# A change to a kernel

A Trainium2 kernel in raw Bass. Each change is traced through the code before it is run; then its result is given, and at the end why.

## The inputs

From the reference program:

~~~python
D_MODEL = 1024
BATCH = 1
SEQ = 256
DEPTH = 2
N_EVEN = (DEPTH + 1) // 2
N_ODD = DEPTH // 2
D_FF = 2816
N_MOD = 9
EPS = 1e-6
ATT_HEADS = 4
ATT_QK_DIM = 64
ATT_V_DIM = 2 * ATT_QK_DIM
QK_COLS = ATT_HEADS * 2 * ATT_QK_DIM
ATT_WIDTH = ATT_HEADS * ATT_V_DIM
Q_BLOCK = 128
POOL_WINDOWS = (2, 4, 8, 16)
POOL_GROUPS = len(POOL_WINDOWS)
POOL_WIDTH = D_MODEL // 2
POOL_GROUP_DIM = POOL_WIDTH // POOL_GROUPS
AB_IN_WIDTH = 2 * QK_COLS + ATT_WIDTH + POOL_WIDTH
MIX_WIDTH = ATT_WIDTH + POOL_WIDTH
CONV_WIDTH = D_MODEL
CONV_K = 3
DN_HEADS = 4
DN_HEAD_DIM = 128
DN_KEY_DIM = DN_HEADS * DN_HEAD_DIM
DN_VAL_DIM = DN_HEADS * DN_HEAD_DIM
DN_CONV = 4
DN_CHUNK = 64
CV_CHANNELS = 512
CV_KERNEL = 31
MLA_HEADS = 4
MLA_Q_LORA = 384
MLA_KV_LORA = 256
MLA_NOPE = 128
MLA_ROPE = 64
MLA_V = 128
ATTN_BLOCK = 128
ROPE_THETA = 10000.0
N_BRANCHES = 3
DEEPNORM_ALPHA = (2 * DEPTH) ** 0.25
DEEPNORM_BETA = (8 * DEPTH) ** -0.25
NORM_EPS = 1e-5
D_IN = sum(IN_SIZES)
def setup_inputs(seed=0):
    out = dict(first_inputs(seed))
    for name, value in second_inputs(seed + 1).items():
        if name != "x":
            out[name + "_2"] = value
    return out
def setup_inputs(seed=0):
    import zlib
    import numpy as np
    out = dict(_drawn_inputs(seed))
    spreads = {}
    factors = {'qk_norm_g': 3.956,
     'lambda_q1': 8.0,
     'lambda_q2': 2.885,
     'subln_g': 2.708,
     'b_gate_2': 8.0,
     'dn_a_log_2': 4.011,
     'dn_dt_bias_2': 3.927,
     'dn_norm_w_2': 8.0,
     'cv_glu_b_2': 8.0,
     'cv_dw_b_2': 8.0,
     'cv_ln_g_2': 8.0,
     'cv_ln_b_2': 8.0,
     'cv_b_pw2_2': 8.0,
     'mla_q_norm_w_2': 8.0,
     'mla_w_uq_2': 2.761,
     'mla_kv_norm_w_2': 8.0}
    for name, (base, spread) in spreads.items():
        noise = np.random.default_rng([zlib.crc32(name.encode()), seed]).standard_normal(out[name].shape)
        drawn = base * np.exp(spread * noise) if base else spread * noise
        out[name] = jnp.asarray(drawn.astype(out[name].dtype))
    for name, factor in factors.items():
        out[name] = (out[name] * factor).astype(out[name].dtype)
    return out
~~~

## The kernel

This version passes the check below. Parts that the changes do not touch are left out, as marked.

~~~python
import math
from contextlib import ExitStack
import concourse.bass as bass
from concourse import mybir
F32 = mybir.dt.float32
F32R = mybir.dt.float32r
BF16 = mybir.dt.bfloat16
I32 = mybir.dt.int32
ALU = mybir.AluOpType
ACT = mybir.ActivationFunctionType
AX = mybir.AxisListType.X
ds = bass.ds
# ... lines 13 to 16 left out
KT = D // P
# ... lines 18 to 42 left out
LEVELS = 7
HALVES = 2 * (LEVELS - 1)
# ... lines 45 to 47 left out
def block_kernel(nc, a, out):
    keep = ExitStack()
    with keep:
# ... lines 51 to 63 left out
        work = sb("work", [P, KT, T])
# ... lines 65 to 159 left out
        x_work = shaped(flat(work), (TT, D))
        x_fm = shaped(flat(work), (TT, KT, P))
# ... lines 162 to 190 left out
        q_nope = work[:, 0:4, :]
# ... lines 192 to 198 left out
        raw_d, d_hi, d_lo = flat(work), flat(y_hi), flat(y_lo)
# ... lines 200 to 203 left out
        ps = keep.enter_context(nc.psum_tensor("ps", [P, 8, 512], F32))
        landed = [sem(f"landed{i}") for i in range(RAW_RING)]
        hi_ready = sem("hi_ready")
        lo_ready = sem("lo_ready")
# ... lines 208 to 247 left out
        evac = sem("evac")
# ... lines 249 to 305 left out
        e_mm = sem("e_mm")
        e_copied = sem("e_copied")
# ... lines 308 to 406 left out
        def call_y(l, j):
            return 8 + 10 * l + j
# ... lines 409 to 413 left out
        def _(sp):
# ... lines 415 to 430 left out
            def load_gu(wg, wu, start, half, wait=True):
                s = slot_free(wait)
                dst = raw[s][:].rearrange("p (k n) -> p k n", k=4)
                ks = slice(4 * half, 4 * half + 4)
# ... lines 435 to 517 left out
            for l in range(2):
# ... lines 519 to 553 left out
                sp.wait_ge(y_lo_ready, call_y(l, 4))
# ... lines 555 to 564 left out
            for t in range(TT):
                for half in range(2):
                    cols = slice(512 * half, 512 * half + 512)
# ... lines 568 to 571 left out
        def _(pool):
# ... lines 573 to 584 left out
            def power(call, n, ready, done, first=0):
                pool.wait_ge(ready, call + 1)
                cols = slice(first, first + n)
# ... lines 588 to 747 left out
        def _(pe):
            at = Place()
            def take(j=0):
                pe.wait_ge(lo_ready, at.n + j + 1)
                return (at.n + j) % HI_RING, (at.n + j) % RAW_RING
# ... lines 753 to 759 left out
            def cols_chunk(bank, vh, vl, kt=KT, n=256, waits=None, order=None, first=0, ms=None):
                s = take()
# ... lines 762 to 782 left out
            def gate_up(s, half, t, bank=None):
# ... lines 784 to 786 left out
                xs = slice(t * P, t * P + P)
# ... lines 788 to 792 left out
            def to_model(h, lw, vh, vl, t, first, final, between=None):
# ... lines 794 to 797 left out
                for k, b in blocks:
                    cols = slice(512 * b, 512 * b + 512)
# ... lines 800 to 832 left out
            def ffn(f, c, src, src_next, grp=None, params=None, last=False):
# ... lines 834 to 838 left out
                def pair(i, with_gates=False):
                    s = take()
# ... lines 841 to 847 left out
                    s = take()
# ... lines 849 to 852 left out
                    s = take()
# ... lines 854 to 858 left out
                s0 = take()
                x_ready(c, 0, 0)
                gate_up(s0, 0, 0)
                s1 = take(1)
# ... lines 863 to 865 left out
                s2 = take(2)
# ... lines 867 to 871 left out
                s3 = take(1)
# ... lines 873 to 878 left out
                s = take()
# ... lines 880 to 889 left out
                sa = take()
# ... lines 891 to 894 left out
                sb_ = take(1)
# ... lines 896 to 899 left out
                sd = take(2)
# ... lines 901 to 921 left out
            def out_rows(s, ks, t, first=False, final=False):
                xs = slice(t * P, t * P + P)
# ... lines 924 to 999 left out
            def by_tokens(s, first_k, t, bank, parts=range(4)):
                h = w_hi[s[0]][:].rearrange("p (k n) -> p k n", k=4)
                lw = w_lo[s[1]][:].rearrange("p (k n) -> p k n", k=4)
                xs = slice(t * P, t * P + P)
# ... lines 1004 to 1008 left out
            def mix_a0():
                slots = [take()]
                x_ready(1, 0, 0)
                by_tokens(slots[0], 0, 0, 0)
                slots.append(take(1))
# ... lines 1014 to 1016 left out
                slots.append(take(2))
# ... lines 1018 to 1029 left out
                def head_squares(tiles):
                    for i in tiles:
                        for t in range(TT):
                            c = (i % 4 * TT + t) * 2
                            last = pe.matmul(ps[:, 4 + i // 4, c:c + 2], work[:, i, t * P:t * P + P], half_sel[:],
# ... lines 1035 to 1042 left out
                for j in range(4):
                    pe.wait_ge(evac, j + 1)
                    cols_chunk(j % 2, x_hi, x_lo)
                    if j == 2:
                        pe.wait_ge(evac, 4)
                        head_squares(range(4))
                pe.wait_ge(evac, 6)
                head_squares(range(4, 8))
                s = take()
# ... lines 1052 to 1066 left out
                def pool_sums():
                    pe.wait_ge(pooled, 1)
                    pe.wait_ge(evac, 8)
# ... lines 1070 to 1082 left out
                def fill(it):
# ... lines 1084 to 1086 left out
                    elif it == 5:
                        out_slots.append(take())
# ... lines 1089 to 1092 left out
                    elif it == 6:
                        out_slots.append(take(1))
# ... lines 1095 to 1097 left out
                def half_sums(t):
                    pe.wait_ge(hd_sq, t + 1)
                    for h in range(HEADS):
                        last = pe.matmul(ps[:, t, h:h + 1], work[:, h, t * P:t * P + P], ones[:, 0:1], start=True, stop=True)
# ... lines 1102 to 1111 left out
                s1, s2 = out_slots[1], take(1)
# ... lines 1113 to 1115 left out
                s3 = take(2)
# ... lines 1117 to 1123 left out
            def mix_a1():
                s0 = take()
                x_ready(4, 0, 0)
                by_tokens(s0, 0, 0, 0)
                s1 = take(1)
# ... lines 1129 to 1131 left out
                s2 = take(2)
# ... lines 1133 to 1138 left out
                s3 = take()
# ... lines 1140 to 1161 left out
                s0 = take()
# ... lines 1163 to 1165 left out
                slots = [take(j) for j in range(2)]
# ... lines 1167 to 1169 left out
                slots.append(take(2))
# ... lines 1171 to 1182 left out
            def mix_b(l):
                evac0 = call_e(l, 0)
                def proj(g, n=256, ms=None):
                    if g >= 3:
                        pe.wait_ge(evac, evac0 + (g - 2))
                    cols_chunk(proj_bank(g), x_hi, x_lo, n=n, ms=ms)
                def proj_part(s, g, m, ks):
                    h = w_hi[s[0]][:].rearrange("p (k n) -> p k n", k=KT)
                    lw = w_lo[s[1]][:].rearrange("p (k n) -> p k n", k=KT)
                    for k in ks:
                        last = split_mm(ps[:, proj_bank(g), T * m:T * m + T], h[:, k, m * P:m * P + P],
                                        lw[:, k, m * P:m * P + P], x_hi[:, k, :], x_lo[:, k, :], k == 0, k == KT - 1)
                    return last
                c = border_b(l, 0)
                s0 = take()
                x_ready(c, 0, 0)
                by_tokens(s0, 0, 0, 3)
                s1 = take(1)
# ... lines 1201 to 1219 left out
                s = take()
# ... lines 1221 to 1232 left out
                def pair_sums(j):
                    pe.wait_ge(qkv_act, l * 6 + (j + 1))
                    for i in (2 * j, 2 * j + 1):
                        for t in range(TT):
                            c = i * TT + t
                            last = pe.matmul(ps[:, 4, c:c + 1], work[:, i, t * P:t * P + P], ones[:, 0:1],
# ... lines 1239 to 1260 left out
                    proj(g, n=128 if g >= 12 else 256)
                pe.wait_ge(dec_exp, l + 1)
                for c in range(2):
                    for h in range(HEADS):
                        kc = qkv[:, 4 + h, c * P:c * P + P]
                        pe.matmul(ps[:, 4 + c, h * P:h * P + P], kc, kc, start=True, stop=True)
                for c in range(2):
                    for h in range(HEADS):
                        last = pe.matmul(ps[:, 6 + c, h * P:h * P + P], qkv[:, 4 + h, c * P:c * P + P],
                                         qkv[:, h, c * P:c * P + P], start=True, stop=True)
                last.then_inc(kk_mm, 1)
                for g in range(13, 15):
                    proj(g, n=128)
                pe.wait_ge(a_ready, l + 1)
                pe.wait_ge(qkv_act, l * 6 + 6)
                for c in range(2):
                    for h in range(HEADS):
                        pe.transpose(ps[:, 4 + c, h * P:h * P + P], qkv[:, 4 + h, c * P:c * P + P], ident[:])
                for c in range(2):
                    for h in range(HEADS):
                        last = pe.transpose(ps[:, 6 + c, h * P:h * P + P], qkv[:, 8 + h, c * P:c * P + P], ident[:])
                last.then_inc(tok_mm, 1)
                proj(15, n=128)
                proj(16, n=128)
                def half(h):
                    return [(i, slice((i % 4) * P, (i % 4) * P + P)) for i in range(4 * h, 4 * h + 4)]
                LOW, HIGH = slice(0, 64), slice(64, P)
                def solve_mm(s, bank, i, lhs, rhs, keep_sum):
                    at_ = (i % 4) * P
                    if s == 1:
                        return pe.matmul(ps[:, bank, at_:at_ + P], lhs[:, i, :], rhs[:, i, :], start=not keep_sum, stop=True,
                                         skip_group_check=True)
                    if s + 1 < LEVELS:
                        tiles = ((LOW, LOW, LOW), (HIGH, HIGH, HIGH))
                    else:
                        tiles = ((HIGH, LOW, HIGH),) if keep_sum else ((LOW, HIGH, LOW),)
                    for k, m, n in tiles:
                        last = pe.matmul(ps[m, bank, at_ + n.start:at_ + n.stop], lhs[k, i, m], rhs[k, i, n],
                                         start=not keep_sum, stop=True, skip_group_check=True)
                    return last
                pe.wait_ge(e_first, l + 1)
                pe.wait_ge(evac, evac0 + 15)
                for h in range(2):
                    pe.matmul(ps[:, 2 + h, :], ident[:], emat[:, 4 * h:4 * h + 4, :], start=True, stop=True,
                              skip_group_check=True)
                pe.wait_ge(tok_done, l + 1)
                for h in range(2):
                    for i, cs in half(h):
                        last = pe.matmul(ps[:, 6 + h, cs], emat[:, i, :], ident[:], start=(i % 4 == 0), stop=True,
                                         skip_group_check=True)
                    last.then_inc(d_mm, 1)
                for s in range(1, LEVELS):
                    pe.wait_ge(b_ready, l * (LEVELS - 1) + s)
                    for h in range(2):
                        pe.wait_ge(d_copied, l * HALVES + (2 * s - 1 + h))
                        for i, cs in half(h):
                            last = solve_mm(s, 4 + h, i, bmat, dmat, False)
                        last.then_inc(t_mm, 1)
                    def parts_ready(h):
                        pe.wait_ge(t_copied, l * HALVES + (2 * s - 1 + h))
                        if s > 1:
                            pe.wait_ge(e_copied, l * HALVES + (2 * s - 3 + h))
                    if s + 1 < LEVELS:
                        for h in range(2):
                            parts_ready(h)
                            for i, cs in half(h):
                                last = solve_mm(s, 6 + h, i, emat, tmat, True)
                            last.then_inc(d_mm, 1)
                    for h in range(2):
                        if s + 1 == LEVELS:
                            parts_ready(h)
                        for i, cs in half(h):
                            last = solve_mm(s, 2 + h, i, tmat, emat, True)
                        last.then_inc(e_mm, 1)
# ... lines 1335 to 1340 stand in the diff
                    pe.matmul(ps[:, 4 + c, h * P:h * P + P], emat[:, i, :], v_beta[:, c, h * P:h * P + P],
                              start=True, stop=True)
                for h in range(HEADS):
                    last = pe.matmul(ps[:, 6, h * P:h * P + P], k_tok[:, 1, h * P:h * P + P], emat[:, 4 + h, :],
                                     start=True, stop=True)
                last.then_inc(u_mm, 1)
                pe.wait_ge(hd_sq, sq_at(l, 0))
                for i in range(5):
                    square = work[:, 4 + i, :] if i < 4 else weights[:]
                    for t in range(TT):
                        c = t if i < 3 else 2 + t
# ... lines 1352 to 1360 stand in the diff
                                     start=True, stop=True)
                last.then_inc(s_mm, 1)
                proj_part(s19, 19, 0, range(4, KT))
                pe.wait_ge(s_ready, l + 1)
                for h in range(HEADS):
                    last = pe.matmul(ps[:, 4, h * P:h * P + P], wt[:, h, :], s_state[:, h, :], start=True, stop=True)
                last.then_inc(ws_mm, 1)
                proj_part(s19, 19, 1, range(4))
                pe.wait_ge(v_new, l + 1)
                for h in range(HEADS):
                    dst = ps[:, 6 + h // 2, T * (h % 2):T * (h % 2) + T]
                    pe.matmul(dst[:, 0:P], u_sb[:, h, :], qk_dec[:, h, :], start=True, stop=True)
                    pe.matmul(dst[:, P:T], s_state[:, h, :], q_dec[:, h, :], start=True, stop=False)
                    last = pe.matmul(dst[:, P:T], u_sb[:, 4 + h, :], qk_dec[:, 4 + h, :], start=False, stop=True)
                last.then_inc(o_mm, 1)
                used(proj_part(s19, 19, 1, range(4, KT)))
                head_rows(4, 3, hd_rstd, call_h(l, 1) + 1)
                proj(20, ms=(0,))
                pe.wait_ge(hd_scaled, l + 3)
                head_sums(4, work, 3, hd_sq, sq_at(l, 1))
                cols_chunk(proj_bank(20), x_hi, x_lo, ms=(1,))
                head_rows(8, 4, hd_rstd, call_h(l, 2) + 1)
                pe.wait_ge(mla_uq, l * 96 + 96)
                for i in range(2):
                    for k in range(3):
                        last = pe.matmul(ps[:, 6, T * i:T * i + T], uq[:, k, 512 + P * i:512 + P * i + P], low[:, k, :],
                                         start=(k == 0), stop=(k == 2))
                last.then_inc(mla_mm, 1)
                def branch_part(j, first, bank, ms=None, waits=True):
                    cols_chunk(bank, y_hi, y_lo, kt=4, n=512, first=first, ms=ms,
                               waits=(lambda i: pe.wait_ge(y_lo_ready, call_y(l, 2 * j) + i // 2 + 1)) if waits else None)
                def branch(j, first, bank, second=None):
                    for c in range(2):
                        if c and second:
                            second()
                        branch_part(j, first, bank + 2 * c, waits=c == 0)
                branch(0, 0, 4, lambda: pe.wait_ge(mla_sb, l * 3 + 1))
                proj(21)
                pe.wait_ge(branch_free, 2 * l + 1)
                for h in range(HEADS):
                    for k in range(3):
                        pe.matmul(ps[:, 4 + h // 2, T * (h % 2):T * (h % 2) + T], uq[:, k, P * h:P * h + P],
                                  low[:, k, :], start=(k == 0), stop=(k == 2))
                pe.wait_ge(mla_ukv, l * 16 + 16)
                for h in range(HEADS):
                    for k in range(2):
                        last = pe.matmul(ps[:, 6 + h // 2, T * (h % 2):T * (h % 2) + T], ukv[:, k, 256 * h:256 * h + P],
                                         low[:, 3 + k, :], start=(k == 0), stop=(k == 1))
                last.then_inc(mla_mm, 1)
                proj(22)
                pe.wait_ge(mla_sb, l * 3 + 2)
                pe.matmul(ps[:, 4, :], rot[:], q_rope[:], start=True, stop=True)
                pe.matmul(ps[:, 3, 0:T], rot[:], k_rope[:], start=True, stop=True).then_inc(rot_mm, 1)
                ukv_v = ukv[:].rearrange("p k (h n) -> p k h n", h=HEADS)
                for t in range(TT):
                    for k in range(2):
                        last = pe.matmul(ps[:, 6 + t, :], low[:, 3 + k, t * P:t * P + P], ukv_v[:, k, :, P:2 * P],
                                         start=(k == 0), stop=(k == 1))
                last.then_inc(mla_mm, 1)
                proj(23)
                pe.wait_ge(rope_done, l + 1)
                pe.wait_ge(hd_sq, sq_at(l, 2))
                for i in range(4):
                    for t in range(TT):
                        pe.matmul(ps[:, 3, t:t + 1], work[:, 4 + i, t * P:t * P + P], ones[:, 0:1],
                                  start=(i == 0 and t == 0), stop=(i == 3), skip_group_check=True)
                        last = pe.matmul(ps[:, 3, 2 + t:3 + t], conv[:, i, t * P:t * P + P], ones[:, 0:1],
                                         start=False, stop=(i == 3), skip_group_check=True)
                last.then_inc(hd_stats, 1)
# ... lines 1430 to 1436 stand in the diff
                    pe.matmul(dst, q_rope[:, h // 2, P * b:P * b + P], k_halves[:, h % 2, 0:P * (b + 1)], start=False, stop=False,
# ... lines 1438 to 1443 stand in the diff
                        if it == 0:
                            pe.wait_ge(cv_scaled, l * 2 + 2)
                        elif m == 0:
                            pe.wait_ge(evac, evac0 + (g - 1))
                        cols_chunk(3 if g % 2 == 0 else 7, x_hi, x_lo, ms=(m,))
                    elif it == 6:
                        pe.wait_ge(evac, evac0 + 28)
                        branch_part(1, 0, 7, (0, 1))
                    else:
                        pe.wait_ge(evac, evac0 + 29)
                        branch_part(1, 0, 2, (2, 3), False)
                attention(l * 8 + 8, 1, score, v_mla, first, fill)
                branch_part(1, 0, 4, waits=False)
                branch(2, 4, 0, lambda: pe.wait_ge(branch_free, 2 * l + 2))
                def y_pair(i):
                    pe.wait_ge(y_lo_ready, call_y(l, 6) + (i + 1))
                y_pair(0)
                for j in range(2):
                    s = take()
                    out_rows(s, (j,), 0, first=j == 0)
                    used(out_rows(s, (j,), 1, first=j == 0))
                slots = [take()]
                y_pair(1)
                out_rows(slots[0], (2, 3), 0)
                slots.append(take(1))
                y_pair(2)
                out_rows(slots[1], (4, 5), 0)
                slots.append(take(2))
                y_pair(3)
                out_rows(slots[2], (6, 7), 0, final=True).then_inc(acc_ready, 1)
                for j in (0, 1):
                    used(out_rows(slots[j], (2 * j + 2, 2 * j + 3), 1))
                turn_x(border_b(l, 1), 0, xt)
                used(out_rows(slots[2], (6, 7), 1, final=True))
            for l in range(2):
                def turn_params():
                    pe.wait_ge(lay_rows, l * (11 * 16) + 11 * 16)
                    pe.transpose(ps[:, 3, 256:380], rows3[:], ident[0:124, 0:124])
                    pe.transpose(ps[:, 3, 0:58], rows1[:], ident[0:58, 0:58])
                    pe.transpose(ps[:, 3, 128:176], rows2[:], ident[0:48, 0:48]).then_inc(lay_turned, 1)
                ffn(l * 2 + 4, 3 * l + 6, xt, xt, params=turn_params)
                pe.wait_ge(lay_cols, l + 1)
                mix_b(l)
                ffn(l * 2 + 5, border_b(l, 1), xt, xt, last=l == 1)
        @block.scalar
        def _(act):
            f = nc.scalar.activation
            at = Place()
            lead = [0]
            def convert():
                chunk_here()
                round_of(slice(0, chunk_cols(at.n))).then_inc(hi_ready, 1)
                at.n += 1
            def chunk_here():
                act.wait_ge(landed[at.raw_slot()], 32 * (at.n // RAW_RING + 1))
                if at.n >= HI_RING:
                    act.wait_ge(chunk_used, at.n - HI_RING + 1)
            def round_of(cols):
                return f(w_hi[at.hi_slot()][:, cols], raw[at.raw_slot()][:, cols], ACT.Copy)
            def first_half():
                chunk_here()
                round_of(slice(0, chunk_cols(at.n) // 2))
            def second_half():
                n = chunk_cols(at.n)
                round_of(slice(n // 2, n)).then_inc(hi_ready, 1)
                at.n += 1
            def ahead(n):
                while at.n < min(n + lead[0], ALL_CHUNKS):
                    convert()
            def chunk_done(n):
                act.wait_ge(chunk_used, n + 1)
            def squared(c, t):
                dst = flat(spare) if (c, t) == (2, 0) else x_work[:, t, :]
                for half in range(2):
                    if c:
                        act.wait_ge(x_new, at_half(c - 1, t, half))
                    cols = slice(512 * half, 512 * half + 512)
                    f(dst[:, cols], xt[:, t, cols], ACT.Square, scale=1.0 / math.sqrt(D),
                      accum_out=sq_sum[:, t, half:half + 1]).then_inc(squares, 1)
            def normed(c, t):
                act.wait_ge(rstd_ready, 2 * c + t + 1)
                for half in range(2):
                    cols = slice(512 * half, 512 * half + 512)
# ... lines 1527 to 1631 left out
            def mix_a0(b):
# ... lines 1633 to 1636 left out
                for t in range(TT):
                    f(v_tok[:, t, :], ps[:, t, :], ACT.Copy).then_inc(evac, 1)
                for j in range(4):
# ... lines 1640 to 1643 left out
                    f(work[:, 2 * j:2 * j + 2, :], src, ACT.Square).then_inc(evac, 1)
                ahead(b + 10)
                chunk_done(b + 7)
                for t in range(TT):
                    f(u_tok[:, t, :], ps[:, 2 + t, :], ACT.Copy).then_inc(evac, 1)
                ahead(b + 11)
                def pool_out(i):
# ... lines 1651 to 1653 left out
                    f(work[:, 4 + i, :], src, ACT.Copy, scale=col)
                    return f(y_hi[:, 4 + i, :], src, ACT.Copy, scale=col)
                def heads_out(t):
# ... lines 1657 to 1659 left out
                    f(work[:, 0:4, t * P:t * P + P], src, ACT.Square).then_inc(hd_sq, 1)
                def heads_round(t):
                    act.wait_ge(y_made, t + 1)
                    ts = slice(t * P, t * P + P)
                    f(y_hi[:, 0:4, ts], work[:, 0:4, ts], ACT.Copy).then_inc(y_hi_ready, 1)
# ... lines 1665 to 1680 left out
            def mix_a1(b):
# ... lines 1682 to 1686 left out
                for j in range(4):
# ... lines 1688 to 1694 left out
                    y_round(4, 2 + j + 1, work, j)
# ... lines 1696 to 1731 left out
            def mix_b(l):
# ... lines 1733 to 1738 left out
                def act_qkv(g):
# ... lines 1740 to 1742 left out
                    if g < 4:
                        act.drain()
                        last = f(work[:, 2 * g:2 * g + 2, :], pair, ACT.Square)
                    last.then_inc(qkv_act, 1)
                def gate_out(g):
# ... lines 1748 to 1760 left out
                    last.then_inc(evac, 1)
# ... lines 1762 to 1765 left out
                for g in range(6):
# ... lines 1767 to 1773 left out
                    last.then_inc(evac, 1)
# ... lines 1775 to 1791 left out
                for g in (6, 7):
                    arrived(g)
                    f(z_act[:, 2 * (g - 6):2 * (g - 6) + 2, :], bank(g).rearrange("p (k n) -> p k n", k=2), ACT.Silu)\
                        .then_inc(evac, 1)
                def glu_out(g):
# ... lines 1797 to 1806 left out
                    last.then_inc(evac, 1)
# ... lines 1808 to 1817 left out
                def low_out(g):
                    arrived(g)
                    f(low[:, g - 12, :], bank(g)[:, 0:T], ACT.Copy).then_inc(evac, 1)
# ... lines 1821 to 1823 left out
                f(work[:, 4:8, :], low[:, 0:4, :], ACT.Square)
# ... lines 1825 to 1829 left out
                for s in range(1, LEVELS):
                    for h in range(2):
                        half_out(tmat, 4, h, t_mm, t_copied, l * HALVES + (2 * s - 1 + h))
                    for h in range(2):
                        half_out(emat, 2, h, e_mm, e_copied, l * HALVES + (2 * s - 1 + h))
# ... lines 1835 to 1841 left out
                f(work[:, 0:4, :], two_banks(6), ACT.Square).then_inc(hd_sq, 1)
                gate_out(18)
                gate_out(19)
                for i in range(2):
                    y_round(0, 6 * l + (7 + i), work, i)
# ... lines 1847 to 1858 left out
                f(work[:, 4:8, :], conv[:], ACT.Square).then_inc(hd_sq, 1)
                gate_out(23)
                gate_out(24)
                for i in range(2):
                    act.wait_ge(cv_scaled, l * 2 + (i + 1))
                    for t in (2 * i, 2 * i + 1):
                        f(work[:, 4 + t, :], conv[:, t, :], ACT.Silu, scale=cols1[:, CB_LNG + t:CB_LNG + t + 1],
                          bias=cols1[:, CB_LNB + t:CB_LNB + t + 1])
                    act.drain()
                    f(y_hi[:, 2 * i:2 * i + 2, :], work[:, 4 + 2 * i:6 + 2 * i, :], ACT.Copy).then_inc(y_hi_ready, 1)
# ... lines 1869 to 1876 left out
                for i in range(2):
                    src = ps[:, i, :].rearrange("p (k n) -> p k n", k=2)
                    f(work[:, 4 + 2 * i:6 + 2 * i, :], src, ACT.Copy)
# ... lines 1880 to 1902 left out
        def _(dve):
# ... lines 1904 to 1906 left out
            def convert():
                dve.wait_ge(hi_ready, at.n + 1)
                rest_of(slice(0, chunk_cols(at.n))).then_inc(lo_ready, 1)
# ... lines 1910 to 1914 left out
            def first_half():
                if at.n < ALL_CHUNKS:
                    dve.wait_ge(hi_ready, at.n + 1)
                    rest_of(slice(0, chunk_cols(at.n) // 2))
            def second_half():
# ... lines 1920 to 1922 left out
                rest_of(slice(n // 2, n)).then_inc(lo_ready, 1)
                at.n += 1
            def ahead(n):
                while at.n < min(n + lead[0], ALL_CHUNKS):
                    convert()
# ... lines 1928 to 1942 left out
            def x_hi_half(c, t, half):
                ks, ts = slice(4 * half, 4 * half + 4), slice(t * P, t * P + P)
                dve.wait_ge(w_ready, at_half(c, t, half))
                v.tensor_copy(x_hi[:, ks, ts], x_fm[:, t, ks, :])
            def x_lo_half(t, half):
                ks, ts = slice(4 * half, 4 * half + 4), slice(t * P, t * P + P)
# ... lines 1949 to 1954 left out
            def x_lo_b(c, t):
                ts = slice(t * P, t * P + P)
                for half in range(2):
                    ks = slice(4 * half, 4 * half + 4)
# ... lines 1959 to 1961 left out
            def gated_x(c, t, done, meanwhile=None):
                for half in range(2):
                    cols = slice(512 * half, 512 * half + 512)
# ... lines 1965 to 1975 left out
            def centred_x(n, t, done, meanwhile=None):
                for half in range(2):
                    cols = slice(512 * half, 512 * half + 512)
# ... lines 1979 to 1994 left out
            def scaled_x(n, t):
                dve.wait_ge(rstd_ready, 2 * n + (t + 1))
                for half in range(2):
                    cols = slice(512 * half, 512 * half + 512)
# ... lines 1999 to 2032 left out
            def gate_rest(grp, n):
                j = gate_blocks(grp)[n // 2]
                g = (GROUPS[grp][0] + j) // 3
                cols = slice(512 * (n % 2), 512 * (n % 2) + 512)
# ... lines 2037 to 2040 left out
            def mod_finish(grp):
# ... lines 2042 to 2045 left out
                for i in range(0, len(blocks), 2):
                    m, two = m0 + blocks[i], min(2, len(blocks) - i)
                    for q in range(4):
                        qs = slice(32 * q, 32 * q + 32)
# ... lines 2050 to 2057 left out
            def ffn(f_no, b, back, border, grp=None, params=None):
                def made(i, t):
                    dve.wait_ge(gate_read, f_no * (2 * PAIRS) + (i * 2 + (t + 1)))
                    ts = slice(t * T, t * T + T)
# ... lines 2062 to 2176 left out
            def y_rest(count, whole, pair):
                dve.wait_ge(y_hi_ready, count)
                sl = slice(2 * pair, 2 * pair + 2)
                lo_of(y_lo[:, sl, :], whole[:, sl, :], y_hi[:, sl, :]).then_inc(y_lo_ready, 1)
# ... lines 2181 to 2279 left out
            def mix_a0(b):
# ... lines 2281 to 2294 left out
                def heads_ready(pair):
                    q, k = slice(2 * pair, 2 * pair + 2), slice(2 * pair + 4, 2 * pair + 6)
# ... lines 2297 to 2301 left out
                    lower, upper = slice(0, QK_DIM), slice(QK_DIM, P)
# ... lines 2303 to 2308 left out
                def heads_scaled(t):
                    dve.wait_ge(hd_rows, t + 3)
                    scaled(work[:, 0:4, t * P:t * P + P], heads_by_half[:, t, :, :], sub_gain[:, 0:1],
                           ps[:, t, :].rearrange("p (h n) -> p h n", h=HEADS)).then_inc(y_made, 1)
                def heads_rest(t):
                    ts = slice(t * P, t * P + P)
                    dve.wait_ge(y_hi_ready, t + 3)
                    lo_of(y_lo[:, 0:4, ts], work[:, 0:4, ts], y_hi[:, 0:4, ts]).then_inc(y_lo_ready, 1)
                def between(it):
                    if it == 3:
                        y_rest(1, work, 2)
                    elif it == 5:
                        y_rest(2, work, 3)
# ... lines 2322 to 2354 left out
            def mix_a1(b):
                ahead(b + 5)
                for j in range(4):
# ... lines 2358 to 2364 left out
                    for tap in range(3):
                        for i in range(2):
                            t = 2 * j + i
                            col = a_cols[:, 53 + 8 * tap + t:54 + 8 * tap + t]
                            if tap == 0:
                                v.tensor_scalar(work[:, t, :], vpad[:, i, 0:T], col, None, ALU.mult)
                            else:
                                v.scalar_tensor_tensor(out=work[:, t, :], in0=vpad[:, i, tap:T + tap], scalar=col,
                                                       in1=work[:, t, :], op0=ALU.mult, op1=ALU.add)
# ... lines 2374 to 2376 left out
                    v.tensor_tensor(work[:, 2 * j:2 * j + 2, :], work[:, 2 * j:2 * j + 2, :],
# ... lines 2378 to 2380 left out
                    y_rest(4 + j + 1, work, j)
# ... lines 2382 to 2392 left out
            def mix_b(l):
                n0 = B_MIX + l * B_LAYER_CH
                def evacuated(g):
                    dve.wait_ge(evac, call_e(l, g + 1))
# ... lines 2397 to 2426 left out
                def taps(n, tiles=(0, 1, 2)):
                    for _ in range(n):
                        for t in tiles:
                            sh = tap_at[t]
                            if sh == TAPS:
                                continue
                            tap_at[t] += 1
                            j = TAPS - 1 - sh
                            wcol = cols3[:, 4 * j + t:4 * j + t + 1]
                            if sh == 0:
                                v.tensor_scalar(conv[:, t, :], glu[:, t, :], wcol, cols1[:, CB_DW + t:CB_DW + t + 1],
                                                ALU.mult, ALU.add)
                            else:
                                v.scalar_tensor_tensor(out=conv[:, t, sh:T], in0=glu[:, t, 0:T - sh], scalar=wcol,
                                                       in1=conv[:, t, sh:T], op0=ALU.mult, op1=ALU.add)
                        dve.drain()
# ... lines 2443 to 2454 left out
                                scalar=cols2[:, 12 * tap + t:12 * tap + t + 1], in1=qkv[:, t, sh:T],
                                op0=ALU.mult, op1=ALU.add)
                        if tap:
                            dve.drain()
                    last.then_inc(conv_done, 1)
                    if g == 3:
                        dve.wait_ge(ab_copied, l + 1)
                        dve.wait_ge(lay_small, l * 32 + 32)
                        v.tensor_tensor(gl[:, 0, :].rearrange("p (t h) -> p t h", t=TT), ab[:, :, 0:4],
                                        bc(head_par[:, 1, :].unsqueeze(1), (P, TT, 4)), ALU.add)
                        dve.drain()
                        v.tensor_scalar(gl[:, 1, :], gl[:, 0, :], -1.0, None, ALU.mult)
                        dve.drain()
                        v.tensor_tensor(gl[:, 1, :], gl[:, 0, :], gl[:, 1, :], ALU.min).then_inc(ab_in, 1)
                    if g == 5:
                        log_decay()
                ahead(n0 + 12)
                head_scales(call_h(l, 0), 4, 16, 1.0, 1e-6)
                v.tensor_scalar(rstd[:, 0:8], rstd[:, 0:8], P ** -0.5, None, ALU.mult).then_inc(hd_scale, 1)
                ahead(n0 + 14)
                dve.wait_ge(hd_rows, call_h(l, 0) + 1)
                for i in range(4):
                    last = v.tensor_tensor(qkv[:, 2 * i:2 * i + 2, :], qkv[:, 2 * i:2 * i + 2, :],
                                           ps[:, 4 + i, :].rearrange("p (k n) -> p k n", k=2), ALU.mult)
                last.then_inc(qk_hat, 1)
                ahead(n0 + 15)
                evacuated(9)
                v.tensor_tensor(glu[:, 0:2, :], glu[:, 0:2, :], sig[:], ALU.mult).then_inc(glu_ready, 1)
                ahead(n0 + 16)
                dve.drain()
                taps(4, (0, 1))
                dve.wait_ge(g_mm, l + 1)
                v.tensor_copy(gcol[:], ps[:, 3, 64:72])
                dve.drain()
                for c in range(2):
                    v.tensor_tensor(emat[:, 4 * c:4 * c + 4, :], ps[:, 4 + c, :].rearrange("p (h n) -> p h n", n=P),
                                    bc(gcol[:, 4 * c:4 * c + 4].unsqueeze(2), (P, 4, P)), ALU.subtract)
                v.tensor_tensor(gl[:, 11, 0:4], ps[:, 4, :].rearrange("p (h n) -> p h n", n=P)[:, :, P - 1],
                                gcol[:, 0:4], ALU.subtract)
                dve.drain()
                v.tensor_scalar(emat[:], emat[:], 0.0, None, ALU.min).then_inc(dec_in, 1)
                taps(3, (0, 1))
                ahead(n0 + 17)
                dve.wait_ge(dec_exp, l + 1)
                v.tensor_tensor(emat[:], emat[:], bc(tri[:].unsqueeze(1), (P, 8, P)), ALU.mult)
                v.tensor_tensor(q_dec[:], q_dec[:], qkv[:, 0:4, P:T], ALU.mult)
                v.tensor_tensor(gl[:, 7, 0:4], gl[:, 10, 4:8], gl[:, 8, 0:4], ALU.mult)
                evacuated(11)
                v.tensor_tensor(glu[:, 2:4, :], glu[:, 2:4, :], sig[:], ALU.mult).then_inc(glu_ready, 1)
                ahead(n0 + 18)
                dve.drain()
                taps(1)
                dve.wait_ge(kk_mm, l + 1)
                for c in range(2):
                    cs = slice(4 * c, 4 * c + 4)
                    v.tensor_tensor(amat[:, cs, :], emat[:, cs, :], ps[:, 4 + c, :].rearrange("p (h n) -> p h n", n=P), ALU.mult)
                    v.tensor_tensor(qk_dec[:, cs, :], emat[:, cs, :], ps[:, 6 + c, :].rearrange("p (h n) -> p h n", n=P), ALU.mult)
                dve.drain()
                v.tensor_tensor(amat[:], amat[:], tmat[:], ALU.mult).then_inc(a_ready, 1)
                dve.drain()
                level(0)
                dve.drain()
                v.tensor_tensor(emat[:], bmat[:], bc(ident[:].unsqueeze(1), (P, 8, P)), ALU.add).then_inc(e_first, 1)
                dve.drain()
                level(1).then_inc(b_ready, 1)
                ahead(n0 + 19)
                dve.wait_ge(tok_mm, l + 1)
                for c in range(2):
                    col = gl[:, 8, 4:8] if c == 0 else gl[:, 7, 0:4]
                    v.tensor_tensor(k_tok[:, c, :].rearrange("p (h n) -> p h n", n=P),
                                    ps[:, 4 + c, :].rearrange("p (h n) -> p h n", n=P),
                                    bc(col.unsqueeze(2), (P, 4, P)), ALU.mult)
                    last = v.tensor_tensor(v_beta[:, c, :].rearrange("p (h n) -> p h n", n=P),
# ... lines 2528 to 2533 stand in the diff
                        v.tensor_copy(dmat[:, 4 * h:4 * h + 4, :], ps[:, 6 + h, :].rearrange("p (h n) -> p h n", n=P))\
# ... lines 2535 to 2550 stand in the diff
                dve.wait_ge(ws_mm, l + 1)
# ... lines 2552 to 2558 stand in the diff
                    last = v.scalar_tensor_tensor(out=low[:, i, :], in0=low[:, i, :], scalar=cols1[:, CB_QN + i:CB_QN + i + 1],
                                                  in1=ps[:, 3, r:r + T], op0=ALU.mult, op1=ALU.mult)
# ... lines 2561 to 2582 stand in the diff
                                           ps[:, 4 + i, :].rearrange("p (k n) -> p k n", k=2), ALU.mult)
                last.then_inc(branch_free, 1)
                ahead(n0 + 27)
                taps(TAPS - tap_at[2])
                dve.drain().then_inc(cv_dve, 1)
                ahead(n0 + 28)
                dve.wait_ge(rot_mm, l + 1)
                v.tensor_tensor(rot_q[:], ps[:, 4, :].rearrange("p (k n) -> p k n", k=2),
                                bc(sin_t[:].unsqueeze(1), (P, 2, T)), ALU.mult)
                v.tensor_tensor(rot_k, ps[:, 3, 0:T], sin_t[:], ALU.mult)
                v.tensor_tensor(q_rope[:], q_rope[:], bc(cos_t[:].unsqueeze(1), (P, 2, T)), ALU.mult)
                v.tensor_tensor(k_rope[:], k_rope[:], cos_t[:], ALU.mult)
                v.memset(k_halves[64:P, 0, :], 0.0)
                v.memset(k_halves[0:64, 1, :], 0.0)
                dve.drain()
                v.tensor_tensor(q_rope[:], q_rope[:], rot_q[:], ALU.add)
                v.tensor_tensor(k_halves[0:64, 0, :], k_rope[0:64, :], rot_k[0:64, :], ALU.add)
                v.tensor_tensor(k_halves[64:P, 1, :], k_rope[64:P, :], rot_k[64:P, :], ALU.add).then_inc(rope_done, 1)
                ahead(n0 + 29)
                dve.wait_ge(hd_stats, call_h(l, 3) + 1)
                mean_moments(3, 512, B_EPS, hd_moment)
                ahead(n0 + 30)
                dve.wait_ge(hd_rstd, call_h(l, 3) + 1)
                mean_scales()
                dve.wait_ge(hd_rows, call_h(l, 3) + 1)
                for i in range(2):
                    pair = conv[:, 2 * i:2 * i + 2, :]
                    v.tensor_tensor(pair, pair, bc(ps[:, 3, 0:T].unsqueeze(1), (P, 2, T)), ALU.mult)
                    dve.drain()
                    v.tensor_tensor(pair, pair, bc(ps[:, 3, T:2 * T].unsqueeze(1), (P, 2, T)), ALU.add)\
                        .then_inc(cv_scaled, 1)
                def between(it):
                    if it < 0:
                        for i in range(2):
                            y_rest(call_y(l, 3 + i), work[:, 4:8, :], i)
                    elif it in (1, 2, 4):
                        ahead(n0 + (None, 31, 32, None, 33)[it])
                attention(l * 8 + 8, 1, 192 ** -0.5, between)
                ahead(n0 + 35)
                for i in range(2):
                    y_rest(call_y(l, 5 + i), work, 2 + i)
                ahead(n0 + 36)
                chunk_done(n0 + 33)
                for m in range(KT):
                    src = ps[:, (7, 3, 4, 5)[m // 2], T * (m % 2):T * (m % 2) + T]
                    last = v.scalar_tensor_tensor(out=gate[:, m, :], in0=src, scalar=cols1[:, CB_PW2 + m:CB_PW2 + m + 1],
                                                  in1=gate[:, m, :], op0=ALU.add, op1=ALU.mult)
                last.then_inc(branch_free, 1)
                dve.drain()
                v.tensor_tensor(merged[:], merged[:], gate[:], ALU.add)
                dve.drain()
                ahead(n0 + 37)
                dve.wait_ge(gate_sig, l + 1)
                for i in range(5):
                    if i == 0:
                        chunk_done(n0 + 34)
                    elif i == 2:
                        ahead(n0 + 38)
                        chunk_done(n0 + 35)
                    elif i == 3:
                        ahead(n0 + 39)
                    if i < 4:
                        sl = slice(2 * i, 2 * i + 2)
                        v.tensor_tensor(gate_b[:, sl, :], gate_b[:, sl, :], ps[:, i, :].rearrange("p (k n) -> p k n", k=2),
                                        ALU.mult)
                        dve.drain()
                        v.tensor_tensor(merged[:, sl, :], merged[:, sl, :], gate_b[:, sl, :], ALU.add).then_inc(y_made, 1)
                    if i == 4:
                        ahead(n0 + 40)
                    if i:
                        y_rest(call_y(l, 6 + i), merged, i - 1)
                ahead(n0 + 41)
                n = call_n(l, 1)
                centred_x(n, 0, lambda half: dve.wait_ge(acc_ready, acc_count_b(l, 1, 0, half)))
# ... lines 2657 to 2711 left out
~~~

## The check

Each version is built for the chip and then run in the instruction-level simulator with its race detector on. The run must end, and the outputs must be finite and agree with the reference within bounds. A version can fail by a data race, a semaphore race, a deadlock, NaN or inf, wrong values, a read of memory that it has not written, or a refusal by the build. The simulator fills memory that was never written with NaN and refuses most reads of bytes that still belong to an earlier tile.

## Change 1, to the kernel above

~~~diff
--- before.py
+++ after.py
@@ -1335,6 +1335,8 @@
                     if s in (2, 3):
                         pe.wait_ge(evac, evac0 + 17)
                         gates_turned(s - 2)
+                s19 = take()
+                proj_part(s19, 19, 0, range(4))
                 pe.wait_ge(e_copied, l * HALVES + HALVES)
                 for i in range(8):
                     c, h = i // 4, i % 4
@@ -1352,9 +1354,6 @@
                         last = pe.matmul(ps[:, 3, c:c + 1], square[:, t * P:t * P + P], ones[:, 0:1],
                                          start=(i == 0 and t == 0), stop=(i in (2, 4)), skip_group_check=True)
                 last.then_inc(hd_stats, 1)
-                pe.wait_ge(evac, evac0 + 17)
-                s19 = take()
-                proj_part(s19, 19, 0, range(4))
                 pe.wait_ge(u_copied, l + 1)
                 for h in range(HEADS):
                     last = pe.matmul(ps[:, 7, h * P:h * P + P], k_tok[:, 0, h * P:h * P + P], u_sb[:, h, :],
@@ -1430,7 +1429,6 @@
                 proj(24)
                 head_rows(4, 3, hd_scale, 2 * l + 2)
                 pe.wait_ge(mla_sb, l * 3 + 3)
-                pe.wait_ge(evac, evac0 + 25)
                 def score(h, j, b, dst):
                     pe.matmul(dst, q_nope[:, h, P * b:P * b + P], k_nope[:, h, 0:P * (b + 1)], start=True, stop=False,
                               skip_group_check=True)
@@ -1438,6 +1436,7 @@
                               skip_group_check=True)
                 def first():
                     cols_chunk(7, x_hi, x_lo)
+                    pe.wait_ge(evac, evac0 + 25)
                 def fill(it):
                     g, m = 26 + it // 2, it % 2
                     if it < 6:
@@ -2528,6 +2527,7 @@
                                            ps[:, 6 + c, :].rearrange("p (h n) -> p h n", n=P),
                                            bc(gl[:, 10, 4 * c:4 * c + 4].unsqueeze(2), (P, 4, P)), ALU.mult)
                 last.then_inc(tok_done, 1)
+                taps(2)
                 def d_out(value):
                     for h in range(2):
                         dve.wait_ge(d_mm, value + h)
@@ -2535,16 +2535,18 @@
                             .then_inc(d_copied, 1)
                 d_out(l * HALVES + 1)
                 for s in range(1, LEVELS):
+                    if s < 5:
+                        taps(1, (0, 1))
                     if s + 1 < LEVELS:
                         dve.wait_ge(t_mm, l * HALVES + 2 * s)
                         level(s + 1).then_inc(b_ready, 1)
                         d_out(l * HALVES + (2 * s + 1))
                 ahead(n0 + 20)
-                taps(1)
+                taps(3)
                 dve.wait_ge(hd_stats, call_h(l, 1) + 1)
                 v.tensor_scalar(moment[:, 0:2], ps[:, 3, 0:2], 1.0 / 384, B_EPS, ALU.mult, ALU.add)
                 v.tensor_scalar(moment[:, 2:4], ps[:, 3, 2:4], 1.0 / 256, B_EPS, ALU.mult, ALU.add).then_inc(hd_moment, 1)
-                taps(1)
+                taps(2)
                 dve.wait_ge(s_mm, l + 1)
                 v.tensor_copy(s_state[:], ps[:, 7, :].rearrange("p (h n) -> p h n", n=P)).then_inc(s_ready, 1)
                 taps(1)
@@ -2552,7 +2554,7 @@
                 v.tensor_tensor(u_sb[:, 4:8, :], u_sb[:, 4:8, :], ps[:, 4, :].rearrange("p (h n) -> p h n", n=P), ALU.subtract)\
                     .then_inc(v_new, 1)
                 ahead(n0 + 21)
-                taps(2)
+                taps(1)
                 dve.wait_ge(hd_rows, call_h(l, 1) + 1)
                 for i in range(5):
                     r = 0 if i < 3 else T
@@ -2561,22 +2563,27 @@
                 last.then_inc(hd_scaled, 1)
                 ahead(n0 + 22)
                 head_scales(call_h(l, 2), 3, 8, 1.0 / P, B_EPS)
-                ahead(n0 + 23)
                 taps(1)
                 dve.wait_ge(hd_rows, call_h(l, 2) + 1)
-                for i in range(2):
+                def delta_scaled(i):
                     sl = slice(2 * i, 2 * i + 2)
                     v.scalar_tensor_tensor(out=work[:, sl, :], in0=out_sb[:, sl, :], scalar=cols1[:, CB_DN:CB_DN + 1],
                                            in1=ps[:, 4 + i, :].rearrange("p (k n) -> p k n", k=2),
                                            op0=ALU.mult, op1=ALU.mult)
-                    dve.drain()
+                def delta_gated(i):
+                    sl = slice(2 * i, 2 * i + 2)
                     v.tensor_tensor(work[:, sl, :], work[:, sl, :], z_act[:, sl, :], ALU.mult).then_inc(y_made, 1)
-                for i in range(2):
-                    y_rest(call_y(l, i + 1), work, i)
+                delta_scaled(0)
+                dve.drain()
+                delta_gated(0)
+                delta_scaled(1)
+                y_rest(call_y(l, 1), work, 0)
+                dve.drain()
+                delta_gated(1)
+                y_rest(call_y(l, 2), work, 1)
+                ahead(n0 + 23)
                 ahead(n0 + 25)
-                taps(6)
-                ahead(n0 + 26)
-                taps(2)
+                taps(3)
                 chunk_done(n0 + 23)
                 for i in range(4):
                     last = v.tensor_tensor(merged[:, 2 * i:2 * i + 2, :], gate[:, 2 * i:2 * i + 2, :],
~~~

### Trace

1. Hunks in order.
 - PE, after the level loop: `s19 = take()` and `proj_part(s19, 19, 0, range(4))` move above `pe.wait_ge(e_copied, l * HALVES + HALVES)`. They write columns 0:256 of bank `proj_bank(19)`.
 - PE, after `hd_stats`: the old copies go, and with them `pe.wait_ge(evac, evac0 + 17)`.
 - PE, before attention: the wait on `evac0 + 25` moves into `first()`, behind `cols_chunk(7, ...)`.
 - DVE: `taps` calls are redistributed (`conv`, `glu`). `ahead(n0 + 23)` moves later and `ahead(n0 + 26)` goes. The delta output on banks 4 and 5 is split into `delta_scaled` and `delta_gated`.

2. Taps count. Tiles 0 and 1 had 4+3+1 = 8 before the solve. New: +2 = 10, four single taps in s = 1..4 = 14, then 3, 2, 1, 1, 1, 3 = 25. Tile 2 has 1+2+3+2+1+1+1+3 = 14. `taps(TAPS - tap_at[2])` then gives 17 more passes, and `if sh == TAPS: continue` stops tiles 0 and 1 after 6. Each pass ends in `dve.drain()`, so the read of `conv` in the next pass is ordered. `conv` and `glu` were already in use before these places. The counts are right.

3. Delta output. `delta_scaled(0)`, drain, `delta_gated(0)` keeps the order on `work[0:2]`. `delta_scaled(1)` writes `work[2:4]`, disjoint. `y_rest(call_y(l, 1), work, 0)` waits `y_hi_ready`, which ACT gives only after `y_made`, so the gated data has landed. A drain stands before `delta_gated(1)`. `y_rest` for pair 1 goes through ACT in the same way.

4. Chunk supply, counted back from the end. `chunk_done(n0 + 35)` covers the second chunk of branch 2, so branch 2 is chunks 34 and 35, branch 1 is 32 and 33, groups 28..26 are 31..29, group 25 is 28, groups 24..21 are 27..24, branch 0 is 22 and 23, group 20 is 21 and group 19 is 20. The old DVE had only reached `ahead(n0 + 20)` when it waited for `s_mm`, which PE raises after taking chunk 20. The passing code therefore needs `lead[0]` of at least 1, and `ahead(n0 + 20)` then covers chunk 20. Before `hd_rows` call 2, PE needs chunk 21; `ahead(n0 + 22)` covers it. Branch 0 (22, 23) and `proj(21)` (24) come under `ahead(n0 + 25)`. No starvation shows on DVE.

5. Could the early `take()` deadlock? DVE reaches `ahead(n0 + 20)` after `d_out` for s = 5, which needs only `t_mm` and `d_mm` from inside the loop. It also needs `hi_ready` from ACT. ACT's conversions around the solve are in left-out lines, so whether chunk 20 is rounded before ACT waits for `u_mm` cannot be read.

6. Which bank is `proj_bank(19)`? The function is left out, so its users must pin it. `proj` waits `evac0 + (g - 2)`. `evacuated(g)` is `call_e(l, g + 1)`, so that wait covers groups up to g-3: three banks in rotation. Banks 3 to 7 carry other work around the projections, so the rotation is 0, 1, 2.

7. Groups 0..5 are qkv, 6 and 7 are z, 8..11 are glu, and 12..16 are the five `low` tiles. The three branches' gates are 24 tiles, twelve groups: 17..28. `fill` ends with 28, which agrees. Step 4 gives chunk 20 for group 19. Groups 17 and 18 have no `proj` call. They come from the `by_tokens` columns (512 columns, four tiles, two groups) through `gates_turned(0)` and `gates_turned(1)`, each filling two tiles by 256 tokens, a whole bank.

8. Where do those two land? They are issued at s = 2 and s = 3. During these levels the solve holds bank `2 + h` (the running E sum, `start=not keep_sum` false), bank `4 + h` and bank `6 + h`. Only banks 0 and 1 are left, freed by `pe.wait_ge(evac, evac0 + 17)`, which covers groups 15 and 16.

9. Are 17 and 18 evacuated before group 19 is written? ACT's level loop shows only `half_out` calls. `gate_out(18)` stands after the `Square` of `two_banks(6)`, which reads the output of `o_mm`. The old `s19` matmuls came before `o_mm` with only `evac0 + 17` waited for. So group 19 cannot be in group 18's bank. `gate_out(17)` can only be after the level loop, and no PE wait covered it either. Banks 0 and 1 are thus both held. Bank 3 takes the `hd_stats` columns, and banks 4 to 7 take the u, k and state products. The passing code leaves bank 2 for group 19. The later waits fit: group 20 waits for 17 (bank 0), 21 for 18 (bank 1), 22 for 19 (bank 2).

10. What holds bank 2 at the new place? In the last trip, s = 6, PE issues `solve_mm(s, 2 + h, i, tmat, emat, True)` and raises `e_mm`. ACT then runs `half_out(emat, 2, h, e_mm, e_copied, l * HALVES + (2 * s - 1 + h))`, reading bank 2 for h = 0 and raising `e_copied` to l*12+11, then bank 3 to l*12+12. In the old order `pe.wait_ge(e_copied, l * HALVES + HALVES)` stood before group 19's first matmul. Now that matmul is issued ahead of it.

11. Does another wait order it? The last `parts_ready` on PE waits `t_copied` and `e_copied` 2s-3+h, i.e. 9 and 10, the copies of level 5. `take()` waits `lo_ready` for chunk 20, which DVE can raise after s = 5's `d_out`, with no tie to ACT's last E copy. `evac0 + 17` was met at s = 2. Nothing orders the new write after ACT's read of bank 2. The Trainium skill's PSUM page states that TensorE writing and ScalarE reading one bank and quadrant at once is a collision and not arbitrated. Bank 2's E sum can also be overwritten by `k == 0` starting the new group in columns 0:256.

12. The `evac0 + 25` move. Attention's body and its banks are left out. If a score went into the bank of group 24 before `first()`, it would be a second race of the same kind. The printed lines do not show it.

13. Weighing. Taps, the drains and the DVE chunk supply hold. The fault is the group 19 matmul against ACT's copy of the last E half from bank 2, reached in layer 0 and inferred from bank occupancy since `proj_bank` is not printed. A deadlock through ACT's chunk order is possible but unsupported. The forecast is a data race on PSUM bank 2.

Verdict before the run: it fails with a data race (chance of passing: 24 in 100).

### Result

The version failed with a data race.

~~~text
PsumBankConflict: PSUM bank conflict (core 0): PE WRITE(ps) and the earlier Activation READ(ps) both use PSUM bank 2, partitions 0-31, and nothing orders them: the earlier instruction is Activation instruction #689 and engine PE is only synchronized with Activation instructions through #688.
Prior Instruction I-16899 : ACT Activation wait:S[e_mm]>=11 out=[dt.float32@mix_mem_set+4096:[[12288, 128], [1, 512]]] in=[dt.float32@ps_set+1024:[[4096, 128], [1, 512]], 0, 1, 0] func=ActivationFunctionType.Copy  update:S[e_copied]++1
Current Instruction I-9174 :  PE Matmult wait:S[lo_ready]>=209 out=[dt.float32@ps_set+1024:[[4096, 128], [1, 256]]] in=[dt.float32r@x_hi_set:[[2048, 128], [1, 256]], dt.float32r@w_hi0_set:[[2048, 128], [1, 128]]] start_tensor_calc=True stop_tensor_calc=False tile_size=(128, 128) tile_position=(0, 0) 
~~~

## Trying a fix

Steps 10 and 11 found this: Activation #689 is the copy behind `e_mm` 11 in layer 0, and nothing orders PE's 256-column write behind `lo_ready` 209 after it in bank 2. A wait for `e_copied` `l * HALVES + HALVES - 1`, here 11, orders the pair and keeps the early issue.

~~~diff
--- before.py
+++ after.py
@@ -1337,4 +1337,5 @@
                         gates_turned(s - 2)
                 s19 = take()
+                pe.wait_ge(e_copied, l * HALVES + HALVES - 1)
                 proj_part(s19, 19, 0, range(4))
                 pe.wait_ge(e_copied, l * HALVES + HALVES)
~~~

Each layer's eleventh `e_copied` increment comes from the h = 0 copy out of bank 2, so group 19 starts after that read while bank 3 may still be copied. ACT needs only `e_mm`, already raised, so no cycle is added. The remaining risk is a later fault hidden by the first one: the moved `evac0 + 25` wait, if attention writes scores before calling `first()`, or the reordered `ahead` calls. The group 25 order looks deliberate, so passing is favoured. Chance of passing: 77 in 100.

The patched version passed the check.

The run confirms that the wait closes the race in both layers, and that no later fault stops the check; the patched version was not run on a chip. It cures the fault: the one added order is the one that was missing. It gives up the overlap of the early matmuls with ACT's copy of bank 2, and keeps that with the copy of bank 3. The try's doubt about scores before `first()` rests on left-out lines.

## Why change 1 failed

The rule is the simulator's: accesses by two engines to the same 32-partition quadrant of one PSUM bank need an order between them. Before the change, `pe.wait_ge(e_copied, l * HALVES + HALVES)` stood ahead of these matmuls and covered the copies of both E halves.

A chip is exposed too (not run). The Trainium skill's PSUM page says a TensorE write and a ScalarE read in one bank and quadrant at once raise an error and can return wrong data. A write that lands earlier than the read also replaces columns 0:256 of the E sum in bank 2.

The trace in hindsight. The forecast was right, and steps 10 and 11 decided it; both hold.

Bank 2 in steps 6 to 9 was inferred, since `proj_bank`, `gates_turned` and the place of `gate_out(17)` are left out; the message settles bank 2 for group 19. Step 3's `y_made` order inside ACT and step 4's chunk numbering also rest on left-out lines.

The deadlock doubt of step 5 and the `evac0 + 25` doubt of step 12 are answered for the simulator: the patched version keeps both edits and passes.

To carry over. When matmuls are hoisted above a semaphore wait, find each other engine's last access to the PSUM bank and quadrants they write, and check that a wait still ahead of them, directly or through a chain of waits, orders them after it; a wait for the weights orders the bank only where such a chain runs through it.
